# A change to a kernel

A Trainium2 kernel in raw Bass. Each change is traced through the code before it is run; then its result is given, and at the end why.

## The inputs

From the reference program:

~~~python
D_MODEL = 2048
BATCH = 1
SEQ = 256
DEPTH = 1
HEAD_DIM = 128
MOBA_HEADS = 8
MOBA_WIDTH = MOBA_HEADS * HEAD_DIM
MOBA_BLOCK = 256
MOBA_TOPK = 3
MOBA_Q_CHUNK = 16
DN_HEADS = 8
DN_WIDTH = DN_HEADS * HEAD_DIM
DN_CONV = 4
DN_CHUNK = 64
NORM_EPS = 1e-6
IN_SPLITS = (MOBA_WIDTH, MOBA_WIDTH, MOBA_WIDTH, MOBA_WIDTH,
             3 * DN_WIDTH, DN_WIDTH,
             DN_HEADS, DN_HEADS,
             D_MODEL, D_MODEL)
IN_WIDTH = sum(IN_SPLITS)
kernel_name = "moba_gated_deltanet_hybrid"
_drawn_inputs = setup_inputs
def setup_inputs(seed: int = 0) -> dict:
    key = jax.random.key(seed)
    ks = jax.random.split(key, 12)
    f32 = jnp.float32
    nrm = lambda k, shape, scale: jax.random.normal(k, shape, f32) * scale
    x = jax.random.normal(ks[0], (BATCH, SEQ, D_MODEL), f32)
    norm_gain = 1.0 + nrm(ks[1], (DEPTH, D_MODEL), 0.02)
    w_in = nrm(ks[2], (DEPTH, D_MODEL, IN_WIDTH), D_MODEL ** -0.5)
    conv_w = nrm(ks[3], (DEPTH, DN_CONV, 3 * DN_WIDTH), DN_CONV ** -0.5)
    a_log = jnp.log(jax.random.uniform(ks[4], (DEPTH, DN_HEADS), f32, 1.0, 16.0))
    dt = jnp.exp(jax.random.uniform(ks[5], (DEPTH, DN_HEADS), f32, math.log(1e-3), math.log(1e-1)))
    dt_bias = dt + jnp.log(-jnp.expm1(-dt))
    dn_norm_gain = 1.0 + nrm(ks[6], (DEPTH, HEAD_DIM), 0.02)
    w_branch_a = nrm(ks[7], (DEPTH, MOBA_WIDTH, D_MODEL), MOBA_WIDTH ** -0.5)
    w_branch_b = nrm(ks[8], (DEPTH, DN_WIDTH, D_MODEL), DN_WIDTH ** -0.5)
    w_out = nrm(ks[9], (DEPTH, D_MODEL, D_MODEL), D_MODEL ** -0.5)
    final_norm_gain = 1.0 + nrm(ks[10], (D_MODEL,), 0.02)
    return {"x": x, "norm_gain": norm_gain, "w_in": w_in, "conv_w": conv_w,
            "a_log": a_log, "dt_bias": dt_bias, "dn_norm_gain": dn_norm_gain,
            "w_branch_a": w_branch_a, "w_branch_b": w_branch_b, "w_out": w_out,
            "final_norm_gain": final_norm_gain}
def setup_inputs(seed=0):
    import zlib
    import numpy as np
    out = dict(_drawn_inputs(seed))
    spreads = {}
    factors = {'norm_gain': 4.98, 'dn_norm_gain': 8.0, 'final_norm_gain': 2.866}
    for name, (base, spread) in spreads.items():
        noise = np.random.default_rng([zlib.crc32(name.encode()), seed]).standard_normal(out[name].shape)
        drawn = base * np.exp(spread * noise) if base else spread * noise
        out[name] = __import__('jax').numpy.asarray(drawn.astype(out[name].dtype))
    for name, factor in factors.items():
        out[name] = (out[name] * factor).astype(out[name].dtype)
    return out
~~~

## The kernel

This version passes the check below. Parts that the changes do not touch are left out, as marked.

~~~python
from contextlib import ExitStack
import concourse.bass as bass
from concourse import mybir
ALU = mybir.AluOpType
ACT = mybir.ActivationFunctionType
AX_X = mybir.AxisListType.X
F32 = mybir.dt.float32
F32R = mybir.dt.float32r
P = 128
SEQ, D = 256, 2048
T = SEQ // P
KT = D // P
H = 8
W = H * P
CH = 512
OFF_A = 0
OFF_B = 4 * W
OFF_BETA = 8 * W
OFF_GATE = OFF_BETA + 2 * H
NG = 2 * D // CH
NC = D // CH
RING = 4
UK = 2
UNITS = 3 * KT // UK
SLOTS = 3 * KT
LEAD = 3
BU = H // UK
OU = KT // UK
FIRST_A = H * UNITS
FIRST_B = FIRST_A + NC * BU
FIRST_O = FIRST_B + NC * BU
LEVELS = 3
BS = 16
EPS = 1e-6
SCALE = float(P) ** -0.5
FAR = -1e30
C_CONV, C_G, C_CUM, C_BETA, C_REST, C_SLOPE, C_ALL = 0, 12, 14, 16, 18, 19, 20
XU = KT // UK
S_DEC, S_TURN, S_CONV, S_SILU, S_KK = 16, 18, 20, 22, 24
S_DEC_FIRST = 20
S_SPREAD = 28
SUB = {29: (0, 3), 30: (3, 5), 31: (5, 8), 32: (8, 10), 33: (10, 13), 34: (13, 15)}
S_V = 34
S_XT, S_Y, S_XY = [36, 42, 48], [38, 44, 50], [40, 46, 52]
S_Y0, S_R1, S_Y1, S_O, S_YT = 55, 57, 59, 61, 65
Q00, Q01, K01, K00, Q11, K11 = range(6)
D01R, D00, D01, D11, D11R = range(5)
M_TURN, M_QK, M_EXP, M_PT, M_PV, M_YT = 34, 36, 40, 42, 44, 46
def build(nc, x, norm_gain, w_in, conv_w, a_log, dt_bias, dn_norm_gain, w_a, w_b, w_out,
          final_gain, out):
    ctx = ExitStack()
    with ctx:
        def sb(name, shape, dt=F32):
            return ctx.enter_context(nc.sbuf_tensor(name, shape, dt))
        def sem(name):
            return ctx.enter_context(nc.semaphore(name))
# ... lines 57 to 67 left out
        x_sb = gate[:, 0:NC, :, :].rearrange("p c t n -> p (c t n)").rearrange("p (t d) -> p t d", t=T)
        last = gate[:, NC + NC // 2, :, :]
        cols = sb("cols", [P, P])
        dn_gain = sb("dn_gain", [P, P])
        alog = sb("alog", [P, H])
        dtb = sb("dtb", [P, H])
        ident = sb("ident", [P, P])
        ones = sb("ones", [P, P])
        causal = sb("causal", [P, P])
        lower = sb("lower", [P, P])
        flip = sb("flip", [P, P])
        causal_flip = sb("causal_flip", [P, P])
        later = sb("later", [P, P])
        later_flip = sb("later_flip", [P, P])
        earlier = sb("earlier", [P, P])
        blocks = sb("blocks", [P, P])
        blocks_neg = sb("blocks_neg", [P, P])
        blocks_half = sb("blocks_half", [P, P])
        delta = sb("delta", [P, BS])
        levels = sb("levels", [P, LEVELS, P])
        own = sb("own", [P, LEVELS, P])
        far = sb("far", [P, 3 * P])
        rx = sb("rx", [P, 6])
        fold = sb("fold", [4 * H, 2 * H])
        half = sb("half", [P, 4])
        tabs = sb("tabs", [P, H, C_ALL])
        hs = sb("hs", [P, C_ALL])
        ba = sb("ba", [P, T, 2 * H])
        sp = sb("sp", [P, 4, T, H])
        gl = sb("gl", [P, T, H])
        cum = sb("cum", [P, 2, T, H])
# ... lines 99 to 102 left out
        convs = sb("convs", [P, 3 * SEQ])
        baT = convs[0:4 * H, 2 * SEQ:3 * SEQ]
        rows = convs[:, 0:P]
        wba = conv[:, 0, :]
        ssk = sb("ssk", [P, T])
        ssq = sb("ssq", [P, T])
        kn = sb("kn", [P, 4, T])
        qn = sb("qn", [P, T])
        decay = sb("decay", [P, 5, P])
        vb = sb("vb", [P, T, P])
        kk = sb("kk", [P, 6, P])
        w = sb("w", [P, P])
        mt = sb("mt", [P, LEVELS, P])
        v = sb("v", [P, P])
        diag = sb("diag", [P, P])
        wc = sb("wc", [P, BS])
        spread = sb("spread", [P, BS, BS])
        lrep = sb("lrep", [P, BS, BS])
        xs = sb("xs", [P, 2, BS])
        xc = sb("xc", [P, BS])
        xe = sb("xe", [P, P])
        xo = sb("xo", [P, P])
        ysb = sb("ysb", [P, P])
        xf = sb("xf", [P, T, P])
        y = sb("y", [P, T, P])
        r1 = sb("r1", [P, P])
        so = sb("so", [P, 2])
        ro = sb("ro", [P, 2, 2])
        yb = sb("yb", [P, T, P])
        mo_nat = sb("mo_nat", [P, T, CH])
        mo_z = sb("mo_z", [P, T, P])
        moT = sb("moT", [P, 2, SEQ])
# ... lines 135 to 141 left out
        pj = [ctx.enter_context(nc.psum_tensor(f"pj{i}", [P, T, CH], F32)) for i in range(2)]
        dn_ps = ctx.enter_context(nc.psum_tensor("dn_ps", [P, 2 * CH], F32))
        mo_ps = ctx.enter_context(nc.psum_tensor("mo_ps", [P, 2 * CH], F32))
        A, B = dn_ps[:, 0:CH], dn_ps[:, CH:2 * CH]
        C, E = mo_ps[:, 0:CH], mo_ps[:, CH:2 * CH]
# ... lines 147 to 152 left out
        const_made, ident_made, const_step = sem("const_made"), sem("ident_made"), sem("const_step")
# ... lines 154 to 160 left out
        cum_done, cum_ready, tabs_ready, tabs_pool = (sem(n) for n in (
            "cum_done", "cum_ready", "tabs_ready", "tabs_pool"))
        baT_ready, ba_turned, beta_exp, table_loaded = (sem(n) for n in (
            "baT_ready", "ba_turned", "beta_exp", "table_loaded"))
        tile0_done = sem("tile0_done")
        dn_nat_ready, mo_nat_ready, gate_ready = sem("dn_nat_ready"), sem("mo_nat_ready"), sem("gate_ready")
        taps_ready, hs_ready, dec_done = sem("taps_ready"), sem("hs_ready"), sem("dec_done")
        dn_turned, conv_step, convs_ready, nat_done = (sem(n) for n in (
            "dn_turned", "conv_step", "convs_ready", "nat_done"))
        dn_z_ready, dn_zg_ready = sem("dn_z_ready"), sem("dn_zg_ready")
        dsub_ready, dexp_ready = sem("dsub_ready"), sem("dexp_ready")
        q_squared, k_squared, norm_eps, norm_inv, weight_ready, norm_ready, qn_ready = (sem(n) for n in (
            "q_squared", "k_squared", "norm_eps", "norm_inv", "weight_ready", "norm_ready", "qn_ready"))
        vb_ready, kk_done, kk_ready, mt_ready = sem("vb_ready"), sem("kk_done"), sem("kk_ready"), sem("mt_ready")
        w_ready, v_ready, vT_done = sem("w_ready"), sem("v_ready"), sem("vT_done")
        diag_ready, wc_ready, spread_ready, spread_done, lrep_ready = (sem(n) for n in (
            "diag_ready", "wc_ready", "spread_ready", "spread_done", "lrep_ready"))
        xs_set, sub_step, xc_ready = sem("xs_set"), sem("sub_step"), sem("xc_ready")
        xe_ready, xo_ready, xf_ready = sem("xe_ready"), sem("xo_ready"), sem("xf_ready")
        y_done, y_ready, xy_done = sem("y_done"), sem("y_ready"), sem("xy_done")
        y0_done, y0_ready, cross_done, r1_ready, y1_done, y1_ready, o_done = (sem(n) for n in (
            "y0_done", "y0_ready", "cross_done", "r1_ready", "y1_done", "y1_ready", "o_done"))
        o_squared, o_mean, ro_ready, yb_ready = (sem(n) for n in (
            "o_squared", "o_mean", "ro_ready", "yb_ready"))
        ybT_done, yb_hi_ready, yb_lo_ready = sem("ybT_done"), sem("yb_hi_ready"), sem("yb_lo_ready")
        mo_z_ready, mo_turned, moT_ready, qk_done = (sem(n) for n in (
            "mo_z_ready", "mo_turned", "moT_ready", "qk_done"))
        sm_ready, mx_ready, prob_ready, rsum_ready = (sem(n) for n in (
            "sm_ready", "mx_ready", "prob_ready", "rsum_ready"))
        max_step = sem("max_step")
        pt_done, pt_ready, pv_done, ya_ready = sem("pt_done"), sem("pt_ready"), sem("pv_done"), sem("ya_ready")
        yaT_done, ya_hi_ready, ya_lo_ready = sem("yaT_done"), sem("ya_hi_ready"), sem("ya_lo_ready")
# ... lines 193 to 200 left out
        def wait_chunk(eng, t, chunk, last_unit):
            if t == 0:
                eng.wait_ge(tile0_done, chunk + 1)
            else:
                eng.wait_ge(unit_used, last_unit + 1)
        def parts(number):
            spare = number - (FIRST_O + NC * OU - RING)
            if spare < 0:
                return w_hi[:, number % RING, :], w_lo[:, number % RING, :]
            cs = slice(spare % 2 * UK * CH, (spare % 2 + 1) * UK * CH)
            return tuple(m[:, :, :].rearrange("p h t -> p (h t)")[:, cs]
                         for m in ((ya_hi, ya_lo), (yb_hi, yb_lo))[spare // 2])
# ... lines 213 to 255 left out
            def chunk(wmat, c, units, first_unit):
                col = c * CH if isinstance(c, int) else sp.snap(c * CH)
                for j in range(units):
                    slot = j % RING
                    sp.wait_ge(lo_ready, c * units + (first_unit + j - RING + 1))
                    for i in reversed(range(UK)):
                        k = UK * j + i
                        sp.dma_start(w_raw[:, slot, i * CH:(i + 1) * CH],
                                     wmat[k * P:(k + 1) * P, bass.ds(col, CH)]).then_inc(w_landed[slot], 16)
# ... lines 265 to 288 left out
        def _(pool):
# ... lines 290 to 313 left out
            pool.iota(sm[:, 0:P], pattern=[[1, P]], base=0, channel_multiplier=-1,
                      allow_small_or_imprecise_dtypes=True).then_inc(const_step, 1)
            pool.iota(sm[:, P:3 * P], pattern=[[1, 2 * P]], base=-P, channel_multiplier=-1,
                      allow_small_or_imprecise_dtypes=True).then_inc(const_step, 1)
            pool.wait_ge(const_step, 14)
            pool.affine_select(out=far[:, 0:P], in_=sm[:, 0:P], compare_op=ALU.is_ge, fill=FAR, base=0,
                               pattern=[[-1, P]], channel_multiplier=1).then_inc(const_step, 1)
            pool.affine_select(out=far[:, P:3 * P], in_=sm[:, P:3 * P], compare_op=ALU.is_ge, fill=FAR, base=P,
                               pattern=[[-1, 2 * P]], channel_multiplier=1).then_inc(const_step, 1)
            done = 16
            for n in range(LEVELS):
                s = BS << n
                every = own[:, n, :].rearrange("p (b c) -> p b c", c=s)
                pool.affine_select(out=every, in_=ones[:, :].rearrange("p (b c) -> p b c", c=s), compare_op=ALU.is_ge,
                                   fill=0.0, base=0, pattern=[[-s, P // s], [0, s]],
                                   channel_multiplier=1).then_inc(const_step, 1)
                pool.wait_ge(const_step, done + 1)
                pool.affine_select(out=every, in_=every, compare_op=ALU.is_ge, fill=0.0, base=s - 1,
                                   pattern=[[s, P // s], [0, s]], channel_multiplier=-1).then_inc(const_step, 1)
                done += 2
            pool.wait_ge(const_step, done)
            pool.tensor_copy(blocks[:, :], own[:, 0, :]).then_inc(const_step, 1)
            pool.tensor_tensor(blocks_neg[:, :], ones[:, :], own[:, 0, :], ALU.subtract).then_inc(const_step, 1)
            pool.tensor_tensor(blocks_half[:, :], ident[:, :], half[:, 2:3].to_broadcast([P, P]), ALU.mult).then_inc(const_step, 1)
            pool.tensor_tensor(diag[:, 0:64], ident[:, 0:64], ident[:, 64:128], ALU.add).then_inc(const_step, 1)
            done += 4
            pool.wait_ge(const_step, done)
            pool.tensor_tensor(blocks_neg[:, :], blocks_neg[:, :], ones[:, :], ALU.subtract).then_inc(const_step, 1)
            pool.tensor_tensor(blocks_half[:, :], own[:, 0, :], blocks_half[:, :], ALU.subtract).then_inc(const_step, 1)
            pool.tensor_tensor(diag[:, 64:96], diag[:, 0:32], diag[:, 32:64], ALU.add).then_inc(const_step, 1)
            done += 3
            pool.wait_ge(const_step, done)
            pool.tensor_tensor(delta[:, :], diag[:, 64:80], diag[:, 80:96], ALU.add).then_inc(const_step, 1)
            done += 1
            for n in range(LEVELS):
                wider = own[:, n + 1, :] if n + 1 < LEVELS else ones[:, :]
                pool.tensor_tensor(levels[:, n, :], wider, own[:, n, :], ALU.subtract).then_inc(const_step, 1)
            done += LEVELS
            pool.wait_ge(const_step, done)
            for n in range(LEVELS):
                s = BS << n
# ... lines 355 to 360 left out
            for h in range(H):
                pool.memset(tabs[:, h, C_SLOPE:C_SLOPE + 1], 2.0 ** (-8.0 * (h + 1) / H) / SCALE).then_inc(tabs_pool, 1)
            pool.wait_ge(const_step, done)
            pool.memset(half[:, 0:2], -0.5).then_inc(const_made, 1)
            def inv_sqrt(dst, src, n):
                return pool.tensor_tensor(dst, src, half[:, 0:n], ALU.pow)
            def output_norm(h):
                pool.wait_ge(o_mean, h + 1)
                inv_sqrt(ro[:, 1, :], ro[:, 0, :], T).then_inc(ro_ready, 1)
            def head(h, first):
# ... lines 371 to 383 left out
                pool.tensor_tensor(dn_z[:, :, :], dn_z[:, :, :],
                                   dn_gain[:, None, :].to_broadcast([P, T, P]), ALU.mult).then_inc(dn_zg_ready, 1)
                pool.wait_ge(norm_eps, h + 1)
                if not first:
# ... lines 388 to 390 left out
                for n in range(LEVELS):
                    pool.tensor_tensor(mt[:, n, :], w[:, :], levels[:, n, :], ALU.mult).then_inc(mt_ready, 1)
                    if n == 0:
                        pool.tensor_copy(xs[:, :, :], delta[:, None, :].to_broadcast([P, 2, BS])).then_inc(xs_set, 1)
                for n in range(LEVELS):
                    pool.wait_ge(v_ready, (LEVELS + 1) * h + n + 1)
                    pool.tensor_tensor(xo[:, :], v[:, :], own[:, n, :], ALU.mult).then_inc(xo_ready, 1)
                pool.wait_ge(v_ready, (LEVELS + 1) * (h + 1))
                if not first:
# ... lines 400 to 422 left out
        def _(pe):
            def keep_busy(n):
                for _ in range(n):
                    pe.transpose(pj[1][:, 1, 0:P], ident[:, :], ident[:, :])
# ... lines 427 to 431 left out
            def turn_x(g):
                pe.wait_ge(x_landed[g], 16)
                if g == 3:
                    pe.wait_ge(cols_ready, 1)
                if g >= 4:
                    pe.wait_ge(xt_lo_ready, 2 * (g - 3))
                for q in range(4):
                    k, t = 2 * g + q // 2, q % 2
                    mm = pe.transpose(banks[g % 4][:, q * P:(q + 1) * P], x_sb[:, t, k * P:(k + 1) * P], ident[:, :])
                mm.then_inc(x_turned, 1)
            def unit(slot, number, hi, lo, k0, bank, kt_all, free, between=None):
                pe.wait_ge(lo_ready, number + 1)
                for t in range(T):
# ... lines 445 to 481 left out
            def dn_step(s, h, first=False):
# ... lines 483 to 496 left out
                        mm = pe.matmul(E[:, t * P:(t + 1) * P], hs[:, C_G + t:C_G + t + 1].to_broadcast([P, P]),
                                       causal[:, :], start=True, stop=True)
                    mm.then_inc(dec_done, 1)
                if s == S_KK:
                    pe.wait_ge(convs_ready, 3 * (h + 1))
                    pe.matmul(A, convs[:, 3 * P:4 * P], convs[:, 0:4 * P], start=True, stop=True)
                    pe.matmul(B[:, 0:2 * P], convs[:, 2 * P:3 * P], convs[:, P:3 * P], start=True, stop=True).then_inc(kk_done, 1)
                    if not first:
                        pe.wait_ge(ya_lo_ready, h)
                    for t in range(T):
                        pe.transpose(C[:, t * P:(t + 1) * P], convs[:, (4 + t) * P:(5 + t) * P], ident[:, :])
                    pe.wait_ge(dsub_ready, 5 * (h + 1))
                    for t in range(T):
                        mm = pe.transpose(E[:, t * P:(t + 1) * P], convs[:, t * P:(t + 1) * P], ident[:, :])
                    mm.then_inc(nat_done, 1)
                if s == S_SPREAD:
                    pe.wait_ge(spread_ready, h + 1)
                    pe.wait_ge(kk_ready, 3 * (h + 1))
                    pe.matmul(A[:, 0:BS * BS], blocks[:, :], spread[:, :, :].rearrange("p j i -> p (j i)"),
                              start=True, stop=True).then_inc(spread_done, 1)
                if s in S_XT:
                    pe.wait_ge(v_ready, (LEVELS + 1) * h + S_XT.index(s) + 1)
                    pe.transpose(B[:, 0:P], v[:, :], ident[:, :]).then_inc(vT_done, 1)
                if s in S_Y:
                    n = S_Y.index(s)
                    pe.wait_ge(xe_ready, LEVELS * h + n + 1)
                    pe.wait_ge(mt_ready, LEVELS * h + n + 1)
                    if n == 0:
                        pe.wait_ge(lrep_ready, h + 1)
                    pe.matmul(A[:, 0:P], mt[:, n, :], xe[:, :], start=True, stop=True).then_inc(y_done, 1)
                if s in S_XY:
                    n = S_XY.index(s)
                    pe.wait_ge(y_ready, LEVELS * h + n + 1)
                    pe.wait_ge(xo_ready, LEVELS * h + n + 1)
                    pe.matmul(B[:, P:2 * P], ysb[:, :], xo[:, :], start=True, stop=True).then_inc(xy_done, 1)
                if s == S_Y0:
                    pe.wait_ge(xf_ready, T * h + 1)
                    pe.matmul(A[:, 0:P], xf[:, 0, :], vb[:, 0, :], start=True, stop=True).then_inc(y0_done, 1)
                if s == S_R1:
                    pe.wait_ge(y0_ready, h + 1)
                    pe.matmul(B[:, P:2 * P], kk[:, Q00, :], y[:, 0, :], start=True, stop=True)
                    pe.matmul(B[:, 0:P], kk[:, K01, :], y[:, 0, :], start=True, stop=True).then_inc(cross_done, 1)
                if s == S_Y1:
                    pe.wait_ge(r1_ready, h + 1)
                    pe.wait_ge(xf_ready, T * h + T)
                    pe.matmul(A[:, P:2 * P], xf[:, 1, :], r1[:, :], start=True, stop=True).then_inc(y1_done, 1)
                if s == S_O:
                    pe.wait_ge(y1_ready, h + 1)
                    pe.matmul(B[:, 2 * P:3 * P], kk[:, Q01, :], y[:, 0, :], start=True, stop=False)
                    pe.matmul(B[:, 2 * P:3 * P], kk[:, Q11, :], y[:, 1, :], start=False, stop=True).then_inc(o_done, 1)
                if s == S_YT:
                    pe.wait_ge(yb_ready, T * h + T)
# ... lines 549 to 551 left out
            def mo_step(s, h, first=False):
# ... lines 553 to 560 left out
                if s == M_QK:
                    pe.wait_ge(moT_ready, h + 1)
                    pe.wait_ge(q_squared, T * h + T)
                    pe.matmul(E[:, 0:P], moT[:, 0, 0:P], moT[:, 1, 0:P], start=True, stop=True)
                    pe.matmul(E[:, P:3 * P], moT[:, 0, P:2 * P], moT[:, 1, :], start=True, stop=True).then_inc(qk_done, 1)
                if s == M_PT:
                    pe.wait_ge(prob_ready, T * h + T)
# ... lines 568 to 570 left out
                if s == M_PV:
# ... lines 572 to 574 left out
                    pe.matmul(E[:, P:2 * P], probT[:, P:2 * P], v[0], start=True, stop=False)
                    pe.matmul(E[:, P:2 * P], probT[:, 2 * P:3 * P], v[1], start=False, stop=True).then_inc(pv_done, 1)
                if s == M_YT:
                    pe.wait_ge(ya_ready, T * h + T)
# ... lines 579 to 581 left out
            def beta_decay_inputs():
                pe.wait_ge(const_made, 1)
                pe.wait_ge(wba_hi_ready, 1)
                pe.wait_ge(wba_lo_ready, 2)
                n = 2 * H
                for k in range(KT):
                    pe.matmul(E[0:2 * n, 0:SEQ], wba_parts[:, k, :, :].rearrange("p e n -> p (e n)"), xt_hi[:, k, :],
                              start=(k == 0), stop=False)
                    mm = pe.matmul(E[0:n, 0:SEQ], wba_parts[:, k, 0, :], xt_lo[:, k, :], start=False, stop=(k == KT - 1))
                mm.then_inc(ba_done, 1)
            def beta_decay_turned():
                pe.wait_ge(baT_ready, 1)
                n = 2 * H
                for t in range(T):
                    mm = pe.matmul(C[:, t * n:(t + 1) * n], baT[:, t * P:(t + 1) * P], fold[:, :], start=True, stop=True)
                mm.then_inc(ba_turned, 1)
            def cumulate():
                pe.wait_ge(g_ready, 1)
                pe.wait_ge(beta_ready, 2)
                g = gl[:, :, :].rearrange("p t h -> p (t h)")
                pe.matmul(C[:, 64:64 + T * H], causal[:, :], g, start=True, stop=True)
                pe.matmul(C[:, 128:128 + T * H], ones[:, :], g, start=True, stop=True)
                pe.matmul(C[:, 192:192 + H], causal_flip[:, :], gl[:, 1, :], start=True, stop=True)
                pe.matmul(C[:, 256:256 + H], flip[:, :], beta[:, 1, :], start=True, stop=True).then_inc(cum_done, 1)
            def iteration(h, first):
                for j in range(1 if first else 0, UNITS):
                    c = j // (KT // UK)
                    k0 = (j % (KT // UK)) * UK
                    def free(t, c=c):
                        if c == 0:
                            if not first:
                                pe.wait_ge(gate_ready, T * h - T + t + 1)
                        if c == 1 and not first:
                            pe.wait_ge(mo_nat_ready, T * h - T + t + 1)
                        if c == 2:
                            pe.wait_ge(dn_nat_ready, T * h + t + 1)
                    if first and j < XU:
                        pe.wait_ge(xt_lo_ready, UK * j + UK)
                    def between(t, j=j):
                        s = T * j + t
                        if not first:
                            dn_step(s + SLOTS, h - 1)
                        dn_step(s, h, first)
                        mo_step(s, h, first)
                        if first and s == 2 * XU - 2:
                            beta_decay_turned()
                        if first and s == 2 * XU + 1:
                            cumulate()
# ... lines 630 to 640 left out
                    def free(t):
                        if number == 0:
                            pe.wait_ge(gate_ready, T * (H - 1) + t + 1)
                        elif number == 1:
                            pe.wait_ge(mo_nat_ready, T * H)
                        else:
                            pe.wait_ge(a_gated, T * (number - 2) + t + 1)
                    def between(t, j=j):
                        dn_step(dn + T * j + t + SLOTS, H - 1)
# ... lines 650 to 654 left out
            def turn_merged(c):
                pe.wait_ge(merged, T * c + T)
                ps = [dn_ps, mo_ps][c % 2]
                if c >= 2:
                    pe.wait_ge(mT_lo_ready, 2 * (c - 1))
                for half in range(2):
                    for q in range(4):
                        i, t = 2 * half + q // 2, q % 2
                        mm = pe.transpose(ps[:, (4 * half + q) * P:(4 * half + q + 1) * P],
                                          gate[:, NC + c, t, i * P:(i + 1) * P], ident[:, :])
                    mm.then_inc(mT_done, 1)
            for c in range(NC):
                def free(t, c=c):
                    if c < 2:
                        pe.wait_ge(a_gated, T * (c + 2) + t + 1)
                    else:
                        pe.wait_ge(b_gated, T * (c - 2) + t + 1)
# ... lines 672 to 678 left out
                def free(t, c=c):
                    if c < 2:
                        pe.wait_ge(b_gated, T * (c + 2) + t + 1)
                    else:
                        pe.wait_ge(sum_ready, T * (c - 2) + t + 1)
# ... lines 684 to 708 left out
        def _(act):
            def split(slot, number, landed, first=False):
                act.wait_ge(w_landed[slot], landed - 16 if slot == 0 else landed)
                if not first:
                    act.wait_ge(unit_used, number - RING + 1)
                act.activation(w_hi[:, slot, :], w_raw[:, slot, :], ACT.Copy).then_inc(hi_ready, 1)
            act.wait_ge(ident_made, 1)
            act.activation(fr[:, 0, 0:1], ident[:, 0:1], ACT.Copy).then_inc(table_loaded, 1)
            act.wait_ge(cols_ready, 1)
            x_banks = [A, B, C, E]
            for g in range(XU):
                act.wait_ge(x_turned, g + 1)
                for k in (2 * g, 2 * g + 1):
                    act.activation(xt_hi[:, k, :], x_banks[g % 4][:, (k % 2) * SEQ:(k % 2 + 1) * SEQ], ACT.Copy,
                                   scale=cols[:, 96 + k:97 + k]).then_inc(xt_hi_ready, 1)
                    if k == 0:
                        act.wait_ge(first_landed, 16)
                        act.activation(w_hi[:, 0, 0:CH], w_raw[:, 0, 0:CH], ACT.Copy).then_inc(first_hi, 1)
                    if k == 1:
                        act.wait_ge(w_landed[0], 16)
                        act.activation(w_hi[:, 0, CH:], w_raw[:, 0, CH:], ACT.Copy).then_inc(hi_ready, 1)
                if g > 0:
                    split(g % RING, g, (g // RING + 1) * 32, g < RING)
            def start_stats():
                act.wait_ge(wba_landed, 16)
                act.activation(wba_parts[:, :, 0, :], wba[:, :].rearrange("p (k n) -> p k n", k=KT),
                               ACT.Copy).then_inc(wba_hi_ready, 1)
                act.activation(gate[:, NC:NC + NC // 2, :, :].rearrange("p c t n -> p (c t n)"), x_sb[:, 0, :], ACT.Square,
                               accum_out=rx[:, 0:1]).then_inc(x_squared_act, 1)
            def tables():
                act.wait_ge(ba_done, 1)
                act.activation(baT[:, :], E[0:4 * H, 0:SEQ], ACT.Copy).then_inc(baT_ready, 1)
                act.wait_ge(rx_ready, 1)
                act.wait_ge(ba_turned, 1)
# ... lines 743 to 753 left out
            def dn_step(s, h, first=False):
# ... lines 755 to 779 left out
                    act.activation(dn_z[:, :, :], dn_nat[:, :, 3 * P:4 * P], ACT.Silu).then_inc(dn_z_ready, 1)
                if s == S_KK:
                    act.wait_ge(nat_done, h + 1)
                    if not first:
                        act.wait_ge(qn_ready, h)
                    for t in range(T):
                        act.activation(dn_nat[:, t, 0:P], E[:, t * P:(t + 1) * P], ACT.Square,
                                       accum_out=ssq[:, t:t + 1]).then_inc(q_squared, 1)
                if s == S_KK + 2:
                    act.wait_ge(norm_ready, h + 1)
                    if not first:
                        act.wait_ge(r1_ready, h)
                    for t in range(T):
                        act.activation(vb[:, t, :], C[:, t * P:(t + 1) * P], ACT.Copy,
                                       scale=kn[:, 3, t:t + 1]).then_inc(vb_ready, 1)
                if s == S_SPREAD:
                    act.wait_ge(spread_done, h + 1)
                    if not first:
                        act.wait_ge(sub_step, 2 * (BS - 1) * h)
                    act.activation(lrep[:, :, :].rearrange("p j i -> p (j i)"), A[:, 0:BS * BS], ACT.Copy).then_inc(lrep_ready, 1)
                if s in S_Y:
                    act.wait_ge(y_done, LEVELS * h + S_Y.index(s) + 1)
                    act.activation(ysb[:, :], A[:, 0:P], ACT.Copy).then_inc(y_ready, 1)
                if s == S_Y0:
                    act.wait_ge(y0_done, h + 1)
                    if not first:
                        act.wait_ge(o_done, h)
                    act.activation(y[:, 0, :], A[:, 0:P], ACT.Copy).then_inc(y0_ready, 1)
                if s == S_Y1:
                    act.wait_ge(y1_done, h + 1)
                    act.activation(y[:, 1, :], A[:, P:2 * P], ACT.Copy).then_inc(y1_ready, 1)
                if s == S_O:
                    act.wait_ge(o_done, h + 1)
                    if not first:
                        act.wait_ge(o_mean, h)
# ... lines 815 to 817 left out
                if s == S_YT:
                    act.wait_ge(ybT_done, h + 1)
                    act.activation(yb_hi[:, bass.ds(h, 1), :].rearrange("p a n -> p (a n)"), A[:, 0:SEQ],
                                   ACT.Copy).then_inc(yb_hi_ready, 1)
            def mo_step(s, h, first=False):
                if s == M_TURN - 2:
# ... lines 824 to 830 left out
                if s == M_TURN:
                    act.wait_ge(mo_turned, h + 1)
                    act.activation(moT[:, :, :].rearrange("p a t -> p (a t)"), C, ACT.Copy).then_inc(moT_ready, 1)
                    if not first:
                        act.wait_ge(ya_ready, T * h)
# ... lines 836 to 844 left out
                if s == M_PT:
                    act.wait_ge(pt_done, h + 1)
                    act.activation(probT[:, :], C[:, 0:3 * P], ACT.Copy).then_inc(pt_ready, 1)
                if s == M_YT:
                    act.wait_ge(yaT_done, h + 1)
                    act.activation(ya_hi[:, bass.ds(h, 1), :].rearrange("p a n -> p (a n)"), C[:, 0:SEQ],
                                   ACT.Copy).then_inc(ya_hi_ready, 1)
            def gates(h, t):
                wait_chunk(act, t, 3 * h + 2, UNITS * h + UNITS - 1)
                act.activation(gate[:, bass.ds(h, 1), t, :].rearrange("p a n -> p (a n)"), pj[0][:, t, :],
                               ACT.Copy, scale=rx[:, 4 + t:5 + t]).then_inc(gate_ready, 1)
            def iteration(h, first):
                for s in range(SLOTS):
# ... lines 858 to 875 left out
            def tail_split(n):
                if n < FIRST_O + NC * OU - RING:
                    split(n % RING, n, (n // RING + 1) * 32)
                else:
                    slot = n % RING
                    act.wait_ge(w_landed[slot], (n // RING + 1) * 32 - (16 if slot == 0 else 0))
                    act.activation(parts(n)[0], w_raw[:, slot, :], ACT.Copy).then_inc(hi_ready, 1)
            for c in range(NC):
                for j in range(BU):
# ... lines 885 to 892 left out
            def merged_hi(c):
                ps = [dn_ps, mo_ps][c % 2]
                for half in range(2):
                    act.wait_ge(mT_done, 2 * c + half + 1)
                    act.activation(xt_hi[:, 4 * c + 2 * half:4 * c + 2 * half + 2, :].rearrange("p k t -> p (k t)"),
                                   ps[:, half * CH:(half + 1) * CH], ACT.Copy).then_inc(mT_hi_ready, 1)
            for n in range(NC * BU):
                tail_split(FIRST_B + n + LEAD)
                if n % BU == 2 and n > BU:
                    merged_hi(n // BU - 1)
            def squares(c):
                for t in range(T):
                    act.wait_ge(sum_ready, T * c + t + 1)
                    if T * c + t >= 2:
                        act.wait_ge(f_squared, T * c + t - 1)
                    act.activation(sq[:, t, :], gate[:, c, t, :], ACT.Square,
                                   accum_out=fs[:, t, c:c + 1]).then_inc(f_squared, 1)
# ... lines 910 to 917 left out
            act.wait_ge(fr_ready, T)
            act.activation(gate[:, 0, 1, :], gate[:, 0, 1, :], ACT.Copy, scale=fr[:, 2, 1:2]).then_inc(y_act, 1)
        @block.vector
        def _(dve):
            def split(slot, number, first=False):
                dve.wait_ge(hi_ready, number + 1)
                dve.tensor_tensor(w_lo[:, slot, :], w_raw[:, slot, :], w_hi[:, slot, :].bitcast(F32),
                                  ALU.subtract).then_inc(lo_ready, 1)
# ... lines 926 to 943 left out
            def start_stats():
# ... lines 945 to 951 left out
                n = 2 * H
                dve.tensor_tensor(fold[:, :], ident[0:2 * n, 0:n], ident[0:2 * n, n:2 * n], ALU.add).then_inc(wba_lo_ready, 1)
                dve.tensor_tensor_reduce(gate[:, NC + NC // 2:2 * NC, :, :].rearrange("p c t n -> p (c t n)"),
                                         x_sb[:, 1, :], x_sb[:, 1, :], 1.0, 0.0, ALU.mult,
                                         ALU.add, rx[:, 1:2]).then_inc(x_squared, 1)
                dve.wait_ge(x_squared, 1)
                dve.wait_ge(x_squared_act, 1)
                dve.tensor_scalar(rx[:, 2:4], rx[:, 0:2], 1.0 / D, EPS, ALU.mult, ALU.add).then_inc(rx_mean, 1)
            def tables():
                dve.wait_ge(ba_ready, T)
                dve.wait_ge(small_landed, 48)
                dve.tensor_tensor(sp[:, 0, :, :], ba[:, :, H:2 * H], dtb[:, None, :].to_broadcast([P, T, H]),
                                  ALU.add).then_inc(tab_step, 1)
                dve.wait_ge(tab_step, 1)
                dve.scalar_tensor_tensor(out=sp[:, 1, :, :], in0=sp[:, 0, :, :], scalar=-1.0, in1=sp[:, 0, :, :],
                                         op0=ALU.mult, op1=ALU.min).then_inc(tab_step, 1)
                dve.wait_ge(beta_exp, 1)
                dve.tensor_scalar(ba[:, :, 0:H], ba[:, :, 0:H], 1.0, None, ALU.add).then_inc(beta_ready, 1)
                dve.wait_ge(beta_ready, 1)
                dve.reciprocal(beta[:, :, :], ba[:, :, 0:H]).then_inc(beta_ready, 1)
                dve.wait_ge(tab_act, 3)
                dve.scalar_tensor_tensor(out=sp[:, 3, :, :], in0=sp[:, 0, :, :], scalar=0.0, in1=sp[:, 2, :, :],
                                         op0=ALU.max, op1=ALU.add).then_inc(tab_step, 1)
                dve.wait_ge(tab_step, 3)
                dve.scalar_tensor_tensor(out=gl[:, :, :], in0=sp[:, 3, :, :], scalar=-1.0,
# ... lines 977 to 993 left out
            def dn_step(s, h, first=False):
                if s == (S_DEC_FIRST if first else S_DEC):
                    dve.wait_ge(dec_done, h + 1)
                    if not first:
                        dve.wait_ge(kk_ready, 3 * h)
                    e1 = E[:, P:2 * P]
                    e1_flip = E[:, 2 * P - 1:P - 1:-1]
                    for block, t, e, mask in ((D00, 0, E[:, 0:P], later), (D11, 1, e1, later_flip),
                                              (D11R, 1, e1_flip, earlier)):
                        dve.scalar_tensor_tensor(out=decay[:, block, :], in0=e,
                                                 scalar=hs[:, C_CUM + t:C_CUM + t + 1], in1=mask[:, :],
                                                 op0=ALU.subtract, op1=ALU.add).then_inc(dsub_ready, 1)
                    for block, e in ((D01, e1), (D01R, e1_flip)):
                        dve.tensor_scalar(decay[:, block, :], e, hs[:, C_REST:C_REST + 1],
                                          0.0, ALU.add, ALU.min).then_inc(dsub_ready, 1)
                if s in (S_TURN, S_CONV):
                    if s == S_TURN:
# ... lines 1011 to 1014 left out
                    for back in ((0, 1) if s == S_TURN else (2, 3)):
                        for p in range(3):
                            tap = hs[:, C_CONV + 4 * p + 3 - back:C_CONV + 4 * p + 4 - back]
                            u_ = dn_ps[:, p * SEQ:(p + 1) * SEQ]
                            if back == 0:
                                dve.tensor_scalar(conv[:, p, :], u_, tap, None, ALU.mult).then_inc(conv_step, 1)
                            else:
                                dve.wait_ge(conv_step, 12 * h + 3 * (back - 1) + p + 1)
                                dve.scalar_tensor_tensor(out=conv[:, p, back:SEQ], in0=u_[:, 0:SEQ - back], scalar=tap,
                                                         in1=conv[:, p, back:SEQ], op0=ALU.mult,
                                                         op1=ALU.add).then_inc(conv_step, 1)
                if s == S_KK:
                    dve.wait_ge(kk_done, h + 1)
# ... lines 1028 to 1034 left out
                    dve.wait_ge(k_squared, T * (h + 1))
                    dve.tensor_scalar(kn[:, 0, :], ssk[:, :], EPS, None, ALU.add).then_inc(norm_eps, 1)
                    dve.wait_ge(norm_eps, h + 1)
                    dve.reciprocal(kn[:, 1, :], kn[:, 0, :]).then_inc(norm_inv, 1)
# ... lines 1039 to 1046 left out
                    for half, at in ((0, P), (1, 0)):
                        dve.scalar_tensor_tensor(
                            out=kk[:, 2 * half:2 * half + 2, :].rearrange("p b n -> p (b n)"),
                            in0=A[:, half * SEQ:(half + 1) * SEQ], scalar=kn[:, 2, 0:1], in1=rows[:, at:at + SEQ],
                            op0=ALU.mult, op1=ALU.mult).then_inc(kk_ready, 1)
                    dve.scalar_tensor_tensor(
                        out=kk[:, Q11:K11 + 1, :], in0=B[:, 0:2 * P].rearrange("p (a n) -> p a n", a=2),
                        scalar=kn[:, 2, 1:2], in1=decay[:, D11:D11R + 1, :],
                        op0=ALU.mult, op1=ALU.mult).then_inc(kk_ready, 1)
                if s == S_KK + 2:
                    dve.wait_ge(kk_ready, 3 * (h + 1))
                    dve.tensor_tensor(w[:, :], kk[:, K00, :], kk[:, K11, :], ALU.add).then_inc(w_ready, 1)
                    dve.wait_ge(w_ready, h + 1)
                    dve.tensor_tensor(diag[:, :], w[:, :], blocks_neg[:, :], ALU.mult).then_inc(diag_ready, 1)
                    dve.wait_ge(diag_ready, h + 1)
                    if not first:
                        dve.wait_ge(spread_done, h)
                    dve.tensor_reduce(wc[:, :], diag[:, :].rearrange("p (b i) -> p i b", i=BS), AX_X, ALU.add).then_inc(wc_ready, 1)
                    dve.wait_ge(wc_ready, h + 1)
                    dve.tensor_tensor(spread[:, :, :], wc[:, None, :].to_broadcast([P, BS, BS]),
                                      delta[:, :, None].to_broadcast([P, BS, BS]), ALU.mult).then_inc(spread_ready, 1)
                    dve.wait_ge(q_squared, T * (h + 1))
                    if not first:
                        dve.wait_ge(o_mean, h)
                    dve.tensor_scalar(qn[:, :], ssq[:, :], EPS, EPS * P, ALU.add, ALU.mult).then_inc(qn_ready, 1)
                if s in SUB:
                    if SUB[s][0] == 0:
                        dve.wait_ge(lrep_ready, h + 1)
                        dve.wait_ge(xs_set, h + 1)
                    for n in range(*SUB[s]):
                        for t, j, later_rows in ((0, n, slice(n + 1, BS)), (1, BS - 1 - n, slice(0, BS - 1 - n))):
                            if n:
                                dve.wait_ge(sub_step, 2 * (BS - 1) * h + 2 * n - 1 + t)
                            dve.scalar_tensor_tensor(out=xs[:, t, later_rows], in0=lrep[:, j, later_rows],
                                                     scalar=xs[:, t, j:j + 1], in1=xs[:, t, later_rows],
                                                     op0=ALU.mult, op1=ALU.add).then_inc(sub_step, 1)
                if s == S_V:
                    dve.wait_ge(sub_step, 2 * (BS - 1) * (h + 1))
                    dve.tensor_tensor(xc[:, :], xs[:, 0, :], xs[:, 1, :], ALU.add).then_inc(xc_ready, 1)
                    dve.wait_ge(xc_ready, h + 1)
                    if not first:
                        dve.wait_ge(xf_ready, T * h)
                    dve.tensor_tensor(v[:, :].rearrange("p (b i) -> p b i", i=BS), xc[:, None, :].to_broadcast([P, P // BS, BS]),
                                      blocks_half[:, :].rearrange("p (b i) -> p b i", i=BS), ALU.mult).then_inc(v_ready, 1)
                if s in S_XT:
                    n = S_XT.index(s)
                    dve.wait_ge(vT_done, LEVELS * h + n + 1)
                    dve.tensor_tensor(xe[:, :], B[:, 0:P], own[:, n, :], ALU.mult).then_inc(xe_ready, 1)
                if s in S_XY:
                    dve.wait_ge(xy_done, LEVELS * h + S_XY.index(s) + 1)
# ... lines 1097 to 1102 left out
                if s == S_O + 1:
# ... lines 1104 to 1107 left out
                    dve.scalar_tensor_tensor(out=ro[:, 0, :], in0=so[:, :], scalar=1.0 / P, in1=qn[:, :],
                                             op0=ALU.mult, op1=ALU.add).then_inc(o_mean, 1)
                    dve.wait_ge(dn_zg_ready, h + 1)
                    dve.wait_ge(ro_ready, h + 1)
# ... lines 1112 to 1120 left out
            def mo_step(s, h, first=False):
                if s == M_QK:
# ... lines 1123 to 1126 left out
                    dve.scalar_tensor_tensor(out=sm[:, :], in0=far[:, :], scalar=hs[:, C_SLOPE:C_SLOPE + 1],
                                             in1=E[:, 0:3 * P], op0=ALU.mult, op1=ALU.add).then_inc(sm_ready, 1)
                    dve.wait_ge(sm_ready, h + 1)
                    dve.tensor_reduce(mx[:, 4:5], sm[:, 0:P], AX_X, ALU.max).then_inc(max_step, 1)
                    dve.tensor_reduce(mx[:, 5:6], sm[:, P:3 * P], AX_X, ALU.max).then_inc(max_step, 1)
                    dve.wait_ge(max_step, 2 * h + 2)
                    dve.tensor_scalar(mx[:, 0:2], mx[:, 4:6], -SCALE, None, ALU.mult).then_inc(mx_ready, 1)
                if s == M_EXP + 1:
                    dve.wait_ge(prob_ready, T * h + T)
# ... lines 1136 to 1168 left out
            def tail_split(n):
                if n < FIRST_O + NC * OU - RING:
                    split(n % RING, n)
                else:
                    dve.wait_ge(hi_ready, n + 1)
                    hi, lo = parts(n)
                    dve.tensor_tensor(lo, w_raw[:, n % RING, :], hi.bitcast(F32), ALU.subtract).then_inc(lo_ready, 1)
            def gate_a(c):
                for t in range(T):
                    wait_chunk(dve, t, 3 * H + c, FIRST_A + BU * c + BU - 1)
                    dve.wait_ge(sig_ready, c + 1)
                    dve.tensor_tensor(gate[:, c, t, :], gate[:, c, t, :], pj[c % 2][:, t, :], ALU.mult).then_inc(a_gated, 1)
            def gate_b(c):
                for t in range(T):
                    wait_chunk(dve, t, 3 * H + NC + c, FIRST_B + BU * c + BU - 1)
                    g = gate[:, NC + c, t, :]
                    dve.tensor_tensor(g, g, pj[c % 2][:, t, :], ALU.mult).then_inc(b_gated, 1)
                    dve.wait_ge(b_gated, T * c + t + 1)
                    dve.tensor_tensor(g, g, gate[:, c, t, :], ALU.add).then_inc(merged, 1)
            for c in range(NC):
                for j in range(BU):
# ... lines 1190 to 1194 left out
            def merged_lo(c):
                ps = [dn_ps, mo_ps][c % 2]
                for half in range(2):
                    dve.wait_ge(mT_hi_ready, 2 * c + half + 1)
                    ks = slice(4 * c + 2 * half, 4 * c + 2 * half + 2)
                    dve.tensor_tensor(xt_lo[:, ks, :].rearrange("p k t -> p (k t)"), ps[:, half * CH:(half + 1) * CH],
                                      xt_hi[:, ks, :].rearrange("p k t -> p (k t)").bitcast(F32),
                                      ALU.subtract).then_inc(mT_lo_ready, 1)
# ... lines 1203 to 1210 left out
            def residual(c, t):
                dve.wait_ge(x_again[c], 16)
                wait_chunk(dve, t, 3 * H + 2 * NC + c, FIRST_O + OU * c + OU - 1)
                g = gate[:, c, t, :]
                dve.tensor_tensor(g, g, pj[c % 2][:, t, :], ALU.add).then_inc(sum_ready, 1)
            fg = gate[:, NC:NC + NC // 2, :, :].rearrange("p c t n -> p (c t n)")
            for n in range(NC * OU - LEAD):
# ... lines 1218 to 1241 left out
_INS = ['x', 'norm_gain', 'w_in', 'conv_w', 'a_log', 'dt_bias', 'dn_norm_gain', 'w_branch_a', 'w_branch_b',
        'w_out', 'final_norm_gain']
def kernel(**inputs):
# ... lines 1245 to 1250 left out
    for name in _INS:
# ... lines 1252 to 1255 left out
        args.append(nc.dram_tensor(f"in_{name}_dram", a.shape, _mybir.dt.from_np(a.dtype), kind="ExternalInput").ap())
    o = nc.dram_tensor("out_dram", (SEQ, D), F32, kind="ExternalOutput").ap()
# ... lines 1258 to 1261 left out
~~~

## The check

Each version is built for the chip and then run in the instruction-level simulator with its race detector on. The run must end, and the outputs must be finite and agree with the reference within bounds. A version can fail by a data race, a semaphore race, a deadlock, NaN or inf, wrong values, a read of memory that it has not written, or a refusal by the build. The simulator fills memory that was never written with NaN and refuses most reads of bytes that still belong to an earlier tile.

## Change 1, to the kernel above

~~~diff
--- before.py
+++ after.py
@@ -38,7 +38,6 @@
 XU = KT // UK
 S_DEC, S_TURN, S_CONV, S_SILU, S_KK = 16, 18, 20, 22, 24
 S_DEC_FIRST = 20
-S_SPREAD = 28
 SUB = {29: (0, 3), 30: (3, 5), 31: (5, 8), 32: (8, 10), 33: (10, 13), 34: (13, 15)}
 S_V = 34
 S_XT, S_Y, S_XY = [36, 42, 48], [38, 44, 50], [40, 46, 52]
@@ -80,7 +79,6 @@
         later = sb("later", [P, P])
         later_flip = sb("later_flip", [P, P])
         earlier = sb("earlier", [P, P])
-        blocks = sb("blocks", [P, P])
         blocks_neg = sb("blocks_neg", [P, P])
         blocks_half = sb("blocks_half", [P, P])
         delta = sb("delta", [P, BS])
@@ -115,8 +113,8 @@
         mt = sb("mt", [P, LEVELS, P])
         v = sb("v", [P, P])
         diag = sb("diag", [P, P])
-        wc = sb("wc", [P, BS])
-        spread = sb("spread", [P, BS, BS])
+        wc = sb("wc", [P, BS, 2])
+        turned = sb("turned", [P, BS, 2 * BS])
         lrep = sb("lrep", [P, BS, BS])
         xs = sb("xs", [P, 2, BS])
         xc = sb("xc", [P, BS])
@@ -173,8 +171,8 @@
             "q_squared", "k_squared", "norm_eps", "norm_inv", "weight_ready", "norm_ready", "qn_ready"))
         vb_ready, kk_done, kk_ready, mt_ready = sem("vb_ready"), sem("kk_done"), sem("kk_ready"), sem("mt_ready")
         w_ready, v_ready, vT_done = sem("w_ready"), sem("v_ready"), sem("vT_done")
-        diag_ready, wc_ready, spread_ready, spread_done, lrep_ready = (sem(n) for n in (
-            "diag_ready", "wc_ready", "spread_ready", "spread_done", "lrep_ready"))
+        diag_ready, wc_ready, turned_ready, lrep_ready = (sem(n) for n in (
+            "diag_ready", "wc_ready", "turned_ready", "lrep_ready"))
         xs_set, sub_step, xc_ready = sem("xs_set"), sem("sub_step"), sem("xc_ready")
         xe_ready, xo_ready, xf_ready = sem("xe_ready"), sem("xo_ready"), sem("xf_ready")
         y_done, y_ready, xy_done = sem("y_done"), sem("y_ready"), sem("xy_done")
@@ -332,7 +330,6 @@
                                    pattern=[[s, P // s], [0, s]], channel_multiplier=-1).then_inc(const_step, 1)
                 done += 2
             pool.wait_ge(const_step, done)
-            pool.tensor_copy(blocks[:, :], own[:, 0, :]).then_inc(const_step, 1)
             pool.tensor_tensor(blocks_neg[:, :], ones[:, :], own[:, 0, :], ALU.subtract).then_inc(const_step, 1)
             pool.tensor_tensor(blocks_half[:, :], ident[:, :], half[:, 2:3].to_broadcast([P, P]), ALU.mult).then_inc(const_step, 1)
             pool.tensor_tensor(diag[:, 0:64], ident[:, 0:64], ident[:, 64:128], ALU.add).then_inc(const_step, 1)
@@ -509,11 +506,6 @@
                     for t in range(T):
                         mm = pe.transpose(E[:, t * P:(t + 1) * P], convs[:, t * P:(t + 1) * P], ident[:, :])
                     mm.then_inc(nat_done, 1)
-                if s == S_SPREAD:
-                    pe.wait_ge(spread_ready, h + 1)
-                    pe.wait_ge(kk_ready, 3 * (h + 1))
-                    pe.matmul(A[:, 0:BS * BS], blocks[:, :], spread[:, :, :].rearrange("p j i -> p (j i)"),
-                              start=True, stop=True).then_inc(spread_done, 1)
                 if s in S_XT:
                     pe.wait_ge(v_ready, (LEVELS + 1) * h + S_XT.index(s) + 1)
                     pe.transpose(B[:, 0:P], v[:, :], ident[:, :]).then_inc(vT_done, 1)
@@ -521,8 +513,6 @@
                     n = S_Y.index(s)
                     pe.wait_ge(xe_ready, LEVELS * h + n + 1)
                     pe.wait_ge(mt_ready, LEVELS * h + n + 1)
-                    if n == 0:
-                        pe.wait_ge(lrep_ready, h + 1)
                     pe.matmul(A[:, 0:P], mt[:, n, :], xe[:, :], start=True, stop=True).then_inc(y_done, 1)
                 if s in S_XY:
                     n = S_XY.index(s)
@@ -792,11 +782,6 @@
                     for t in range(T):
                         act.activation(vb[:, t, :], C[:, t * P:(t + 1) * P], ACT.Copy,
                                        scale=kn[:, 3, t:t + 1]).then_inc(vb_ready, 1)
-                if s == S_SPREAD:
-                    act.wait_ge(spread_done, h + 1)
-                    if not first:
-                        act.wait_ge(sub_step, 2 * (BS - 1) * h)
-                    act.activation(lrep[:, :, :].rearrange("p j i -> p (j i)"), A[:, 0:BS * BS], ACT.Copy).then_inc(lrep_ready, 1)
                 if s in S_Y:
                     act.wait_ge(y_done, LEVELS * h + S_Y.index(s) + 1)
                     act.activation(ysb[:, :], A[:, 0:P], ACT.Copy).then_inc(y_ready, 1)
@@ -1059,12 +1044,16 @@
                     dve.wait_ge(w_ready, h + 1)
                     dve.tensor_tensor(diag[:, :], w[:, :], blocks_neg[:, :], ALU.mult).then_inc(diag_ready, 1)
                     dve.wait_ge(diag_ready, h + 1)
-                    if not first:
-                        dve.wait_ge(spread_done, h)
-                    dve.tensor_reduce(wc[:, :], diag[:, :].rearrange("p (b i) -> p i b", i=BS), AX_X, ALU.add).then_inc(wc_ready, 1)
+                    dve.tensor_reduce(wc[:, :, :], diag[:, :].rearrange("p (b e i) -> p i e b", e=2, i=BS), AX_X, ALU.add
+                                      ).then_inc(wc_ready, 1)
                     dve.wait_ge(wc_ready, h + 1)
-                    dve.tensor_tensor(spread[:, :, :], wc[:, None, :].to_broadcast([P, BS, BS]),
-                                      delta[:, :, None].to_broadcast([P, BS, BS]), ALU.mult).then_inc(spread_ready, 1)
+                    dve.transpose(turned[:, :, :].rearrange("p i n -> p (i n)"),
+                                  wc[:, :, :, None].to_broadcast([P, BS, 2, BS])).then_inc(turned_ready, 1)
+                    dve.wait_ge(turned_ready, h + 1)
+                    if not first:
+                        dve.wait_ge(sub_step, 2 * (BS - 1) * h)
+                    dve.tensor_tensor(lrep[:, :, :], turned[:, :, 0:BS].rearrange("p i j -> p j i"),
+                                      turned[:, :, BS:2 * BS].rearrange("p i j -> p j i"), ALU.add).then_inc(lrep_ready, 1)
                     dve.wait_ge(q_squared, T * (h + 1))
                     if not first:
                         dve.wait_ge(o_mean, h)
~~~

### Trace

1. The hunks in order.
- Constants: `S_SPREAD = 28` is removed.
- Buffers: `blocks` [P, P] is removed. `wc` grows to [P, 16, 2], `spread` goes, and `turned` [P, 16, 32] appears.
- Semaphores: `spread_ready` and `spread_done` go, `turned_ready` appears, and `lrep_ready` stays.
- Pool constants: the line `pool.tensor_copy(blocks[:, :], own[:, 0, :]).then_inc(const_step, 1)` is removed.
- PE: the S_SPREAD matmul into A[:, 0:256] is removed with its waits on `spread_ready` and `kk_ready`. At S_Y with n == 0 the wait on `lrep_ready` goes.
- ACT: the S_SPREAD copy of A into `lrep` is removed with its waits on `spread_done` and `sub_step`.
- DVE at S_KK + 2: the reduce keeps the block parity e. A `dve.transpose` fills `turned`, and an add of two halves writes `lrep` after a wait on `sub_step`.

2. Names. Do any uses of `blocks`, `spread`, `spread_done` or `S_SPREAD` remain in the printed lines? The matmul, the ACT copy and the DVE wait `spread_done, h` all left with the diff. `blocks_neg` and `blocks_half` are built from `ones`, `ident` and `own`, not from `blocks`. No printed dangling name remains.

3. Values of the new reduce. `diag` is w times `blocks_neg`, which is zero outside the 16 x 16 diagonal blocks. Column 32b + 16e + i goes to wc[p, i, e], summed over b = 0..3. For row p = 37 (block 2, parity 0) the nonzero columns are 32..47, so wc[37, i, 0] holds the row and wc[37, i, 1] is 0. For p = 127 (block 7, parity 1) the row is in wc[127, i, 1]. The input has three free dimensions, i, e and b, and all are element steps.

4. Values of the transpose. The Trainium skill, on the Vector engine, says the DVE transpose works in independent 32 x 32 blocks, SBUF to SBUF. The input is 16 x 2 x 16 = 512 columns, which is 16 blocks, and the output is 512 columns. Column 32i + 16e + r of the input is wc[p, i, e]. So turned[32B + q, i, n] = wc[32B + n, i, q // 16]. For output partition 37 (B = 1, q = 5, e = 0) only n = 0..15 is nonzero, holding rows 32..47. For partition 127 (B = 3, q = 31, e = 1) only n = 16..31 is nonzero, holding rows 112..127. The add of the halves gives lrep[p, j, i] = row j of p's block, column i. The removed matmul gave the sum over the block of wc[row, i] * delta[row, j], which is the same number. The mathematics closes.

5. Is the transpose operand legal? It is fp32 in SBUF with a zero-step last dimension, and its shape [P, 16, 2, 16] faces a flat [P, 512] output. The element counts agree, and the first two free dimensions of the input are contiguous. Whether the builder insists on equal ranks is not on the printed lines, and the Trainium skill does not say. This stays a small open risk for a build refusal.

6. Ordering on DVE. The reduce waits on `diag_ready`, the transpose on `wc_ready`, and the add on `turned_ready`, each h + 1. The next head's reduce overwrites `wc` only after turned_ready reached h + 1 in the previous head. The next transpose overwrites `turned`, which the previous add read. SUB at n = 0 waits for `lrep_ready`, h + 1, so DVE has seen that add complete. Overwriting `lrep` for h = 1 waits for sub_step 2 * 15 * 1 = 30, which is all 30 increments of head 0. These links close.

7. Bank A after the removal. Could the S_Y matmul at n = 0 write A[:, 0:P] while DVE still reads A for `kk`? PE waits for `xe_ready`, LEVELS * h + 1. The DVE instruction that raises it comes after DVE's own `kk_ready, 3 * (h + 1)` wait, so the A reads are complete. ACT no longer reads A between those points. This also closes without the removed `lrep_ready` wait.

8. The pool constants. How many increments does const_step now receive before each wait? After the two `far` selects `done = 16`. The LEVELS loop gives two selects per trip: its first trip waits for 17 and ends with done = 18, the middle ends with 20, the last with 22. `pool.wait_ge(const_step, done)` waits for 22 and passes.

9. Before the change the next group had four increments: `blocks` copy, `blocks_neg`, `blocks_half` and `diag[:, 0:64]`, so const_step reached 26, and `done += 4` made 26. After the change three increments remain, so const_step reaches 25. The line `done += 4` is not in the diff and stays, so the following `pool.wait_ge(const_step, done)` still asks for 26.

10. Could a spare increment lie in the lines left out before the iotas? The passing version waits for 14 directly before selects that read the iota output, and for done + 1 = 17 before the in-place select on `every`. A spare earlier increment would let that 17 be met before the first select completed, and the in-place read would be unordered; the Trainium skill, on GPSIMD, says consecutive Pool instructions are no barrier between its cores. The passing version is free of that race, so the count is exact and nothing spare exists. All later increments to const_step printed are Pool instructions behind the blocked wait.

11. What follows from 25 < 26? The Pool queue stops. `delta`, `levels` and the -0.5 memset that increments `const_made` are never issued. PE in `beta_decay_inputs` does `pe.wait_ge(const_made, 1)` and stops, so `ba_done` never arrives, ACT's `tables` blocks, and the rest of the kernel blocks with it. No other engine feeds the missing increment on the printed lines.

12. Weighing. The lrep rewrite itself checks out in value and order. The stale `done += 4` stops Pool on every schedule, before any head runs. The only earlier event would be a build refusal of the transpose operand, which nothing printed supports. The forecast is a hang on const_step at 25 against a wait for 26.

Verdict before the run: it deadlocks (chance of passing: 3 in 100).

### Result

The version deadlocked.

~~~text
DeadlockException: Deadlock detected!
simulate(): machine quiescent with 25 timeline(s) still parked — deadlock:
  core 0 I-1059: parked on SemWait { wait: SyncWait { sync_type: semaphore, id: 121, ant_name: Some("const_made"), wait_mode: sem_ge_imm, wait_value: Some(1), wait_reg: None }, receive_overhead_ns: 12 }
  core 0 I-2875: parked on SemWait { wait: SyncWait { sync_type: semaphore, id: 135, ant_name: Some("ba_done"), wait_mode: sem_ge_imm, wait_value: Some(1), wait_reg: None }, receive_overhead_ns: 8 }
  core 0 I-3547: parked on SemWait { wait: SyncWait { sync_type: semaphore, id: 121, ant_name: Some("const_made"), wait_mode: sem_ge_imm, wait_value: Some(1), wait_reg: None }, receive_overhead_ns: 7 }
  core 0 I-742: parked on SemWait { wait: SyncWait { sync_type: semaphore, id: 123, ant_name: Some("const_step"), wait_mode: sem_ge_imm, wait_value: Some(26), wait_reg: None }, receive_overhead_ns: 35 }
[cut]
~~~

## Trying a fix

Steps 9 to 11 found this fault: I-742 is the Pool wait for const_step at 26, while only 25 increments can arrive. The waits for const_made (I-1059, I-3547) and ba_done (I-2875) follow from it. The printed message is cut.

~~~diff
--- before.py
+++ after.py
@@ -334,5 +334,5 @@
             pool.tensor_tensor(blocks_half[:, :], ident[:, :], half[:, 2:3].to_broadcast([P, P]), ALU.mult).then_inc(const_step, 1)
             pool.tensor_tensor(diag[:, 0:64], ident[:, 0:64], ident[:, 64:128], ALU.add).then_inc(const_step, 1)
-            done += 4
+            done += 3
             pool.wait_ge(const_step, done)
             pool.tensor_tensor(blocks_neg[:, :], blocks_neg[:, :], ones[:, :], ALU.subtract).then_inc(const_step, 1)
~~~

The count becomes 22 + 3 = 25, and every later target derived from done drops by one with it, so each wait again counts all its increments. The run reached the simulator, so the transpose operand passed the build. The new risk is its first execution: the simulator may order the zero-step input or the blocks differently, and an ordering on a left-out line may have leaned on spread_done. Both look small beside the closed value and order checks. Chance of passing: 87 in 100.

The patched version passed the check.

The pass confirms that the stale total was what stopped the run, and the zero-step transpose operand, the values in `lrep` and the order without `spread_done` also passed, though the patched version was not run on a chip. The patch cures the fault: the wait for 25 still covers all three remaining producers. It gives up no overlap and no part of the change, and no other printed total needs mending.

## Why change 1 failed

The rule is arithmetic from the code: a wait for at least a count must not ask for more than the increments that can precede it. Before the change `done += 4` matched four increments in the group, which kept this wait and every later one formed from `done` exact. A chip would hang too (not run): the Trainium skill on debugging hangs names unsatisfiable semaphore waits as a usual cause.

The trace in hindsight. The verdict before the run was right, and by the true cause. Steps 9 and 11 decided it, and they hold. Step 8's recount of the loop, 18, 20, 22, holds. Step 10's conclusion, that no spare increment exists, holds: the wait for 26 stayed parked. Its argument is weaker than it reads. The rule it quotes concerns partitions that a different core wrote, while the in-place select on `every` covers the same partitions as the select before it, so each core reads only what it wrote itself. The message, not that rule, settles the count. Step 5 left open whether the builder takes the zero-step transpose operand with unequal ranks. The patched version keeps that operand and passes, which settles it for the build and the simulator. The same pass supports the values in step 4 and the ordering in steps 6 and 7 there; none of this was run on a chip.

To carry over. When a change deletes an instruction that carries `then_inc`, recount the hand-kept total behind every later wait on that semaphore, here `done` for `const_step`, even if the deleted result has no reader left.
